# A change to a kernel

A Trainium2 kernel in Tile. Each change is traced through the code before it is run; then its result is given, and at the end why.

## The inputs

From the reference program:

~~~python
D_MODEL = 1024
BATCH = 1
SEQ = 256
DEPTH = 2
N_A_LAYERS = max(1, DEPTH // 2)
N_B_LAYERS = DEPTH - N_A_LAYERS
D_RNN = 1536
N_RNN_BLOCKS = 16
RNN_BLOCK = D_RNN // N_RNN_BLOCKS
CONV_WIDTH = 4
RGLRU_C = 8.0
D_FF = -(-8 * D_MODEL // (3 * 256)) * 256
N_HEADS = 16
N_KV_GROUPS = 4
HEADS_PER_GROUP = N_HEADS // N_KV_GROUPS
D_QK = 96
D_V = 64
ROPE_DIMS = D_QK // 4
ROPE_THETA = 500000.0
CMP_BLOCK = 32
CMP_STRIDE = 16
CMP_HIDDEN = 256
SEL_BLOCK = 64
SEL_TOPK = 8
WINDOW = 512
Q_BLOCK = 128
N_BRANCH = 3
EPS = 1e-6
DEPTH_2 = 1
CHUNK = 64
N_PREV_CHUNKS = 8
BAND = (N_PREV_CHUNKS + 1) * CHUNK
HEAD_DIM = 64
H_A = 8
H_B = 4
V_DIM_B = 2 * HEAD_DIM
W_A = H_A * HEAD_DIM
QK_B = H_B * 2 * HEAD_DIM
W_B = H_B * V_DIM_B
REL_CLIP = 128
N_REL = 2 * REL_CLIP + 1
ROT_DIM = HEAD_DIM // 4
D_FF_2 = 4 * D_MODEL
LN_EPS = 1e-5
RMS_EPS = 1e-5
NEG_INF = -1e30
DEEPNORM_ALPHA = (2.0 * DEPTH_2) ** 0.25
DEEPNORM_BETA = (8.0 * DEPTH_2) ** -0.25
N_GATES = 2
def setup_inputs(seed=0):
    out = dict(first_inputs(seed))
    for name, value in second_inputs(seed + 1).items():
        if name != "x":
            out[name + "_2"] = value
    return out
def setup_inputs(seed=0):
    import zlib
    import numpy as np
    out = dict(_drawn_inputs(seed))
    spreads = {}
    factors = {'norm_g': 3.971,
     'a_conv_b': 3.758,
     'a_b_ra': 8.0,
     'a_b_ix': 8.0,
     'kv_norm_g': 8.0,
     'cmp_pos_k': 8.0,
     'cmp_pos_v': 12.178,
     'b_gate_bias': 52.41,
     'b_gate_2': 6.33,
     'rel_bias_2': 2.995,
     'lambda_q1_2': 8.0,
     'lambda_k1_2': 8.0,
     'lambda_q2_2': 46.568,
     'lambda_k2_2': 36.936,
     'subln_g_2': 5.672,
     'ln1_b_2': 2.708,
     'ln2_b_2': 2.798}
    for name, (base, spread) in spreads.items():
        noise = np.random.default_rng([zlib.crc32(name.encode()), seed]).standard_normal(out[name].shape)
        drawn = base * np.exp(spread * noise) if base else spread * noise
        out[name] = __import__('jax').numpy.asarray(drawn.astype(out[name].dtype))
    for name, factor in factors.items():
        out[name] = (out[name] * factor).astype(out[name].dtype)
    return out
~~~

## The kernel

This version passes the check below. Parts that the changes do not touch are left out, as marked.

~~~python
from contextlib import ExitStack
import numpy as np
import concourse.bass as bass
import concourse.tile as tile
from concourse import mybir
F32 = mybir.dt.float32
F32R = mybir.dt.float32r
I32 = mybir.dt.int32
AF = mybir.ActivationFunctionType
ALU = mybir.AluOpType
AX = mybir.AxisListType
PSUM = bass.MemoryType.PSUM
P = 128
T = 256
DM = 1024
KD = 8
DR = 1536
NR = 12
DFF = 2816
# ... lines 20 to 26 stand in the diff
NEG = -1.0e30
EPS1 = 1e-6
EPS2 = 1e-5
ALPHA = 2.0 ** 0.25
PW = 1024
QK_SCALE = 96.0 ** -0.5
HM = 72
CV = {}
_cv_n = 0
def _cv(name, n):
    global _cv_n
    CV[name] = _cv_n
    _cv_n += n
for _n, _w in (
    ("g00", 8), ("g01", 8), ("g10", 8), ("g11", 8), ("gkv", 8), ("gfin", 8),
    ("l1g", 8), ("l1b", 8), ("l2g", 8), ("l2b", 8),
    ("cw", 48), ("cb", 12), ("bra", 12), ("bix", 12), ("lam", 12),
# ... lines 44 to 49 left out
for _n, _w in (("ident", 128), ("tri", 128), ("cos", 256), ("sin", 256), ("cmk", 32), ("cm01", 32)):
# ... lines 51 to 56 left out
def _proj_cols(base, h0):
    rope = np.concatenate([base + _perm96(h)[1] for h in range(h0, h0 + 4)])
    r0 = np.concatenate([base + _perm96(h)[0] for h in (h0, h0 + 1)])
    r1 = np.concatenate([base + _perm96(h)[0] for h in (h0 + 2, h0 + 3)])
    return rope, r0, r1
def stream_order():
    o = []
    km = lambda n: o.extend([(n, i) for i in range(4)])
    km("win_k")
    o.extend([("win", j) for j in (4, 5, 6, 7, 8, 9, 12, 13)])
    o.extend([("gra", 0), ("gix", 0), ("win", 10), ("win", 11), ("gra", 1), ("gix", 1), ("win", 14), ("win", 15),
              ("gra", 2), ("gix", 2), ("win", 16), ("win", 17), ("gra", 3), ("gix", 3), ("win", 18), ("win", 19),
              ("win", 20), ("win", 21), ("wout", 0), ("wout", 1), ("win", 22), ("win", 23)])
    o.extend([("wout", k) for k in range(2, 12)])
    def ffn(l):
        km(f"gu{l}_k")
        for f in range(2, NF):
            o.extend([(f"gu{l}", f), (f"gu{l}", NF + f)])
            if f >= 3:
                o.append((f"dn{l}", f - 3))
        o.extend([(f"dn{l}", f) for f in range(NF - 3, NF)])
    ffn(0)
    km("kv_k")
    o.append(("kv", "vc1"))
    km("v1")
    o.extend([("kv", n) for n in ("ks_rope", "ks_r0", "ks_r1", "kw_rope", "kw_r0", "kw_r1")])
    o.extend([("w1k", i) for i in range(8)])
    o.extend([("w1v", i) for i in range(4)])
    for g in range(4):
        o.extend([("q", g, n) for n in range(3)])
    o.extend([("wo", k) for k in range(8)])
    ffn(1)
    km("qb_k")
    o.extend([("in2", j) for j in range(16, 20)])
    km("vb")
    o.extend([("in2", j) for j in range(0, 8)])
    km("va")
    o.extend([("in2", 24 + j) for j in range(8)])
    o.extend([("in2", 32), ("wab", 0), ("in2", 33), ("wab", 1)])
    for m in range(2, 8):
        o.extend([("wo2", m - 2), ("in2", 32 + m), ("wab", m)])
    o.extend([("wo2", 6), ("wo2", 7)])
    km("f1_k")
    o.extend([("f1", 4), ("f1", 5)])
# ... lines 101 to 117 stand in the diff
    kv = d["kv_w"]
    kc = _proj_cols(0, 0)
    ks = _proj_cols(640, 0)
    kw = _proj_cols(1280, 0)
    kvc = {
        "kc_rope": kc[0], "kc_r0": kc[1], "kc_r1": kc[2],
        "vc0": 384 + np.arange(128), "vc1": 512 + np.arange(128),
        "ks_rope": ks[0], "ks_r0": ks[1], "ks_r1": ks[2],
        "kw_rope": kw[0], "kw_r0": kw[1], "kw_r1": kw[2],
    }
    wv1 = np.concatenate([kv[:, 1024:1280], kv[:, 1664:1920]], 1)
    wq = d["b_w_q"][0]
    in2 = d["w_in_2"][0]
    pk = np.concatenate([np.arange(32, 96), np.arange(0, 32)])
    w1k = d["cmp_w1_k"].reshape(32, 96, 256)[:, pk, :]
    w1v = d["cmp_w1_v"].reshape(16, 128, 256)
    ar = lambda j: np.arange(j * 128, j * 128 + 128)
    def mo(w, cols):
        k = w.shape[0] // 128
        return w[:, cols].reshape(k, 128, 128).transpose(1, 0, 2).reshape(128, k * 128)
    def kmaj(w, cl, i):
        x = np.concatenate([w[i * 256:(i + 1) * 256, c] for c in cl], 1)
        return x.reshape(2, 128, 512).transpose(1, 0, 2).reshape(128, 1024)
    def band(wb, g):
# ... lines 142 to 144 left out
        return np.concatenate([dn[128 * a:128 * a + 128, 128 * b:128 * b + 128] for b, a in BANDS], 1)
    for idx, key in enumerate(order):
        t = key[0]
        if t == "win_k":
            a = kmaj(w_in, [ar(j) for j in range(4)], key[1])
        elif t == "win":
            a = mo(w_in, ar(key[1]))
        elif t == "gra":
            a = band(d["a_w_ra"][0], key[1])
        elif t == "gix":
            a = band(d["a_w_ix"][0], key[1])
        elif t == "wout":
            a = d["a_w_out"][0][key[1] * 128:(key[1] + 1) * 128]
        elif t in ("gu0_k", "gu1_k"):
            a = kmaj(d["ffn_w_gu"][int(t[2])], [ar(0), ar(NF), ar(1), ar(NF + 1)], key[1])
        elif t in ("gu0", "gu1"):
            a = mo(d["ffn_w_gu"][int(t[2])], ar(key[1]))
        elif t in ("dn0", "dn1"):
            a = d["ffn_w_down"][int(t[2])][key[1] * 128:(key[1] + 1) * 128]
        elif t == "kv_k":
            a = kmaj(kv, [kvc[n] for n in ("kc_rope", "vc0", "kc_r0", "kc_r1")], key[1])
        elif t == "kv":
            a = mo(kv, kvc[key[1]])
        elif t in ("v1", "vb", "va"):
            w = {"v1": wv1, "vb": in2[:, 2560:3072], "va": in2[:, 1024:1536]}[t]
            a = w[key[1] * 256:(key[1] + 1) * 256].reshape(2, 128, 512).transpose(1, 0, 2).reshape(128, 1024)
        elif t == "w1k":
            a = w1k[key[1] * 4:key[1] * 4 + 4].transpose(1, 0, 2).reshape(96, 1024)
        elif t == "w1v":
            a = w1v[key[1] * 4:key[1] * 4 + 4].transpose(1, 0, 2).reshape(128, 1024)
        elif t == "q":
            a = mo(wq, _proj_cols(0, 4 * key[1])[key[2]])
        elif t == "wo":
            a = d["b_w_o"][0][key[1] * 128:(key[1] + 1) * 128]
        elif t == "qb_k":
            a = kmaj(in2, [ar(12 + j) for j in range(4)], key[1])
        elif t == "in2":
            a = mo(in2, ar(key[1]))
        elif t == "wab":
            a = np.concatenate([mo(d["w_branch_a_2"][0], ar(key[1])), mo(d["w_branch_b_2"][0], ar(key[1]))], 1)
        elif t == "wo2":
            a = d["w_out_2"][0][key[1] * 128:(key[1] + 1) * 128]
        elif t == "f1_k":
            a = kmaj(d["w_ff1_2"][0], [ar(j) for j in range(4)], key[1])
        elif t == "f1":
# ... lines 190 to 197 stand in the diff
    return out.reshape(n // 2, P, 2 * PW)
BANDS = ((0, 0), (0, 1), (1, 0), (1, 1), (1, 2), (2, 1), (2, 2))
def pack_small(d):
    cv = np.zeros((P, _cv_n), np.float32)
    def put(name, a):
        a = np.asarray(a, np.float32)
        if a.ndim == 1:
            a = a.reshape(-1, 128).T if a.size >= 128 else a[:, None]
        cv[:a.shape[0], CV[name]:CV[name] + a.shape[1]] = a
    for l in range(2):
        for j in range(2):
            put(f"g{l}{j}", d["norm_g"][l, j])
    put("gkv", d["kv_norm_g"])
# ... lines 211 to 213 left out
    put("l2g", d["ln2_g_2"][0])
    put("l2b", d["ln2_b_2"][0])
    put("cw", d["a_conv_w"][0].reshape(4, 12, 128).transpose(2, 0, 1).reshape(128, 48))
    put("cb", d["a_conv_b"][0])
    put("bra", d["a_b_ra"][0].reshape(-1))
    put("bix", d["a_b_ix"][0].reshape(-1))
# ... lines 220 to 223 left out
    cv[:, CV["tiny"]] = 1e-30
    cv[:, CV["hpi"]] = np.pi / 2
    inv2 = np.float32(500000.0) ** (-np.arange(0, 16, 2, dtype=np.float32) / np.float32(16))
    for u in (0, 64):
        cv[u:u + 8, CV["invf"]] = inv2
        cv[u + 8:u + 16, CV["invf"]] = inv2
        cv[u:u + 8, CV["sgn2"]] = -1.0
        cv[u + 8:u + 16, CV["sgn2"]] = 1.0
    for j in range(4):
        cv[32 * j:32 * j + 32, CV["bmask"] + j] = 0.5
    cb = np.zeros((P, _cb_n), np.float32)
    q = np.arange(128)
    cb[:, CB["ident"]:CB["ident"] + 128] = np.eye(128)
    cb[:, CB["tri"]:CB["tri"] + 128] = np.where(q[None, :] <= q[:, None], 0.0, NEG)
    inv = np.float32(500000.0) ** (-np.arange(12, dtype=np.float32) * np.float32(2) / np.float32(24))
    ang = (np.arange(T, dtype=np.float32)[None, :] * inv[:, None]).astype(np.float64)
    for j in range(4):
# ... lines 241 to 246 left out
        cb[32 * j:32 * j + 32, CB["cos"]:CB["cos"] + T] = c
        cb[32 * j:32 * j + 32, CB["sin"]:CB["sin"] + T] = s
    for qt in range(2):
        ok = (np.arange(NC)[None, :] * 16 + 31) <= (q[:, None] + 128 * qt)
        cb[:, CB["cmk"] + 16 * qt:CB["cmk"] + 16 * qt + NC] = np.where(ok, 0.0, NEG)
        cb[:, CB["cm01"] + 16 * qt:CB["cm01"] + 16 * qt + NC] = np.where(ok, 1.0, 0.0)
    pk = np.concatenate([np.arange(32, 96), np.arange(0, 32)])
    posk = np.ascontiguousarray(d["cmp_pos_k"][:, pk].T)
    posv = np.concatenate([d["cmp_pos_v"].T, d["cmp_pos_v"].T], 0)
    w2k = np.zeros((P, 2, 128), np.float32)
    src = d["cmp_w2_k"].reshape(2, 128, 96).transpose(1, 0, 2)
    w2k[:, :, 0:64] = src[:, :, 32:96]
    w2k[:, :, 96:128] = src[:, :, 0:32]
    w2v = d["cmp_w2_v"].reshape(2, 128, 64).transpose(1, 0, 2)
    wg = d["b_w_q"][0][:, 1536:1584].reshape(8, 128, 48).transpose(1, 0, 2)
    rel = d["rel_bias_2"][0]
    ext = np.concatenate([np.repeat(rel[:, 256:257], 127, 1), rel[:, ::-1]], 1)
    win = np.lib.stride_tricks.sliding_window_view(ext[:, :383], 256, axis=1)
    bias = win[:, ::-1, :].transpose(1, 0, 2)
    lamv = np.broadcast_to(
# ... lines 267 to 273 stand in the diff
    def __init__(self, g):
        self.g = g
        self.done = False
    def step(self):
        if not self.done:
            try:
                next(self.g)
            except StopIteration:
                self.done = True
class _Locks:
    def __init__(self):
        self.n = {}
    def hold(self, name, cap=1, n=1):
        while self.n.get(name, 0) + n > cap:
            yield
        self.n[name] = self.n.get(name, 0) + n
    def drop(self, name, n=1):
        self.n[name] -= n
class Build:
    locks = _Locks
    RAWB = 4
    SPB = 6
    LA = 4
    LAD = 3
    def __init__(self, ctx, tc, aps, dbg=None):
        self.tc = tc
# ... lines 300 to 306 stand in the diff
        self.hi_i = self.lo_i = 0
        self.pool_lo = set()
        self.pos = 0
        self.gens = []
        mk = lambda name, bufs=1, **k: ctx.enter_context(tc.tile_pool(name=name, bufs=bufs, **k))
        self.cp = mk("consts")
        self.wp = mk("weights")
        self.hp = mk("stream")
        self.psp = mk("psum", space=PSUM)
    def dump(self, name, src, rows=None):
        k = "dbg_" + name
        if k in self.ap:
            self.nc.sync.dma_start(self.ap[k], src)
    def spawn(self, g):
        h = _Gen(g)
        self.gens.append(h)
        return h
    def tick(self):
        for h in list(self.gens):
            h.step()
        self.gens = [h for h in self.gens if not h.done]
    def ensure(self, h):
        n = 0
        while not h.done:
            self.tick()
            n += 1
            assert n < 1000, "stuck"
    def _dma_to(self, c):
        n = (len(self.order) + 1) // 2
        while self.dma_i <= min(c, n - 1):
            i = self.dma_i
            t = self.wp.tile([P, 2, PW], F32, tag="raw", name=f"raw{i}", bufs=self.RAWB)
            src = self.ap["ws"][i].rearrange("p (a n) -> p a n", a=2)
            if i < 2:
                c = 4 if i == 0 else 2
                w = 2 * PW // c
                for a in range(c):
                    o = a * w
                    self.nc.sync.dma_start(t.rearrange("p a n -> p (a n)")[:, o:o + w],
                                           self.ap["ws"][i][:, o:o + w])
# ... lines 347 to 350 left out
    def _dims(self, key):
        if key[0] == "w1k":
            return 96, PW
        if key[0] in ("gra", "gix"):
            return P, 896
        return P, PW
    def _hi_to(self, i):
        while self.hi_i <= min(i, len(self.order) - 1):
            j = self.hi_i
            self._dma_to(j // 2)
            r, n = self._dims(self.order[j])
            src = self.raw[j // 2][:r, j & 1, :n]
            hi = self.wp.tile([P, PW], F32R, tag="whi", name=f"whi{j}", bufs=self.SPB)
            for s in self._parts(j, n):
                self.nc.scalar.activation(hi[:r, s], src[:, s], AF.Copy)
            self.sp[j] = hi
            self.hi_i += 1
    def _lo_to(self, i):
        while self.lo_i <= min(i, len(self.order) - 1):
            j = self.lo_i
            self._hi_to(j)
            r, n = self._dims(self.order[j])
# ... lines 373 to 375 left out
            eng = self.nc.gpsimd if self.order[j] in self.pool_lo else self.nc.vector
            for s in self._parts(j, n):
                eng.tensor_tensor(lo[:r, s], src[:, s], hi[:r, s].bitcast(F32), ALU.subtract)
            self.sp[j] = (hi, lo)
            self.lo_i += 1
    def _parts(self, j, n):
        c = 2 if j < 2 else 1
        return [slice(a * n // c, (a + 1) * n // c) for a in range(c)]
    def take(self, key):
        i = self.pos
        assert self.order[i] == key, (self.order[i], key)
        self.pos += 1
        self._dma_to((i + self.LA) // 2 + self.LAD)
        self._hi_to(i + self.LA)
        self._lo_to(i + self.LA - 1)
        return self.sp.pop(i)
    def bank(self, i, cols=512, name="ps"):
        return self.psp.tile([P, cols], F32, tag=f"b{i}", name=f"{name}_b{i}", bufs=1)
    def mm(self, out, lhsT, rhs, start, stop):
        self.nc.tensor.matmul(out, lhsT, rhs, start=start, stop=stop, skip_group_check=True)
    def mm3(self, out, w, a, start, stop):
        (wh, wl), (ah, al) = w, a
        self.mm(out, wh, ah, start, False)
        self.mm(out, wh, al, False, False)
        self.mm(out, wl, ah, False, stop)
    def blk(self, w, b):
        s = slice(b * 128, (b + 1) * 128)
        return w[0][:, s], w[1][:, s]
    def m_outer(self, key, out, act, kn=8, w=None, b0=0):
        if w is None:
            w = self.take(key)
        for k in range(kn):
            self.mm3(out, self.blk(w, b0 + k), act(k), k == 0, k == kn - 1)
            if k % 4 == 3:
                self.tick()
    def k_first(self, name, outs, act):
        for i in range(4):
            w = self.take((name, i))
            for kk in range(2):
                k = 2 * i + kk
                for m in range(4):
                    out, first = outs[m]
                    self.mm3(out, self.blk(w, kk * 4 + m), act(k), first and k == 0, k == 7)
                self.tick()
    def k_outer(self, key, accs, act, first, last):
        w = self.take(key)
        for m in range(8):
            out, st = accs[m]
            self.mm3(out, self.blk(w, m), act, first and st, last)
            if m % 4 == 3:
                self.tick()
    def accs_pairs(self, banks):
        ts = [self.bank(b, name="acc") for b in banks]
        out = []
        for m in range(8):
            out.append((ts[m // 2][:, (m & 1) * T:(m & 1) * T + T], m & 1 == 0))
        return ts, out
    def col(self, name, j=0, n=1, rows=slice(0, P)):
        c = CV[name] + j
        return self.cv[rows, c:c + n]
    def load_consts(self):
        nc, ap = self.nc, self.ap
        cp = self.cp
        self.hT = self.hp.tile([P, KD, T], F32, name="hT")
        for i in range(4):
            nc.scalar.dma_start(self.hT[:, 2 * i:2 * i + 2], ap["x"][:, 2 * i:2 * i + 2])
            if i == 0:
                self.cv = cp.tile([P, _cv_n], F32, name="cv")
                nc.scalar.dma_start(self.cv, ap["cv"])
        self.cb = cp.tile([P, _cb_n], F32, name="cb")
        nc.scalar.dma_start(self.cb, ap["cb"])
        cbs = lambda n, w: self.cb[:, CB[n]:CB[n] + w]
        self.ident = cbs("ident", 128)
# ... lines 449 to 451 left out
    def load_consts2(self):
# ... lines 453 to 458 left out
        tri = self.cb[:, CB["tri"]:CB["tri"] + 128]
# ... lines 460 to 465 left out
    def newton(self, pool, v, n, name):
        nc = self.nc
        t = pool.tile([P, n], F32, tag=f"nw_t{n}", name=name + "_t", bufs=2)
        y = pool.tile([P, n], F32, tag=f"nw_y{n}", name=name + "_y", bufs=2)
        nc.vector.tensor_scalar(t.bitcast(I32), v.bitcast(I32), 1, None, ALU.logical_shift_right)
        nc.vector.tensor_scalar(y.bitcast(I32), t.bitcast(I32), -1, 0x5F3759DF, ALU.mult, ALU.add)
        for _ in range(3):
            nc.vector.tensor_tensor(t, y, y, ALU.mult)
            nc.vector.scalar_tensor_tensor(t, t, -0.5, v, ALU.mult, ALU.mult)
            nc.vector.scalar_tensor_tensor(y, t, 1.5, y, ALU.add, ALU.mult)
        return y
    def colsum(self, ps, c0, s):
        for tt in range(2):
            self.mm(ps[:, c0 + tt:c0 + tt + 1], s[:, tt * 128:(tt + 1) * 128], self.ones[:, 0:1], True, True)
    def diag(self, colt, name):
        out = []
        for tt in range(2):
            dg = self.sm.tile([P, P], F32, tag="diag", name=f"{name}{tt}", bufs=4)
            self.nc.vector.tensor_scalar(dg, self.ident, colt[:, tt:tt + 1], None, ALU.mult)
            out.append(dg)
        return out
    def bcast(self, ps, c0, dgs):
        for tt in range(2):
            self.mm(ps[:, c0 + tt * 128:c0 + tt * 128 + 128], self.ones, dgs[tt], True, True)
    def fold(self, s2, name):
        s = self.sm.tile([P, T], F32, tag="fold", name=name, bufs=2)
        self.nc.gpsimd.tensor_tensor(s, s2[:, 0], s2[:, 1], ALU.add)
        return s
    def rms_stats(self, s, bank, eps, res, name, wait=0):
        nc = self.nc
        for _ in range(wait):
            yield
        ps = self.bank(bank, name=name)
        self.colsum(ps, 0, s)
        v = self.sm.tile([P, 2], F32, tag="var", name=name + "v", bufs=2)
        nc.vector.tensor_scalar(v, ps[:, 0:2], 1.0 / DM, eps, ALU.mult, ALU.add)
        rc = self.newton(self.sm, v, 2, name)
        c = self.sm.tile([P, 2], F32, tag="rcol", name=name + "c", bufs=2)
        nc.vector.tensor_copy(c, rc)
        dgs = self.diag(c, name + "d")
        for _ in range(4):
# ... lines 507 to 510 left out
        r = self.sm.tile([P, T], F32, tag="rrow", name=name + "r", bufs=2)
        nc.scalar.activation(r, ps2[:, 0:T], AF.Copy)
        res["col"], res["row"] = c, r
    def split_act(self, hi, lo, src, g):
        nc = self.nc
        nc.scalar.activation(hi, src, AF.Copy, scale=g)
        nc.vector.scalar_tensor_tensor(lo, src, g, hi.bitcast(F32), ALU.mult, ALU.subtract)
    def act_pair(self, name):
        return [self.hp.tile([P, KD, 258], F32R, tag=t, name=name + t, bufs=1) for t in ("xh", "xl")]
    def residual(self, accs, gname, name, scale_in=None):
        nc = self.nc
        xh, xl = self.act_pair(name)
        tot = self.sm.tile([P, 2, T], F32, tag="sqs", name=name + "s", bufs=1)
        def evac(b):
            if accs is not None and b < 4:
                hs = self.hT[:, 2 * b:2 * b + 2]
                nc.vector.tensor_tensor(hs, accs[b].rearrange("p (a t) -> p a t", a=2), hs, ALU.add)
        evac(0)
        for b in range(4):
            hs = self.hT[:, 2 * b:2 * b + 2]
            if accs is None:
                self._hi_to(b)
            evac(b + 1)
            for k in (2 * b, 2 * b + 1):
                self.split_act(xh[:, k, 0:T], xl[:, k, 0:T], self.hT[:, k], self.col(gname, k))
            if accs is None:
                self._lo_to(b)
            if b == 0:
                nc.scalar.activation(tot, hs, AF.Square)
            else:
                sq = self.sm.tile([P, 2, T], F32, tag="sq", name=f"{name}q{b}", bufs=2)
# ... lines 542 to 546 left out
    def recurrent(self, ctx):
        nc, tc = self.nc, self.tc
        pool = ctx.enter_context(tc.tile_pool(name="rg", bufs=1))
        V = nc.vector
# ... lines 551 to 555 left out
        hst = self.spawn(self.rms_stats(s, 7, EPS1, st, "st0", wait=5))
# ... lines 557 to 587 left out
        def gate_chain(pss, g, hold):
            c0 = 3 * g
            t2 = pool.tile([P, 3, T], F32, tag="t2", name=f"t2_{g}", bufs=4)
# ... lines 591 to 648 left out
        def gates(g, banks):
# ... lines 650 to 653 left out
            for n, half in (("gra", 0), ("gix", 1)):
                w = self.take((n, g))
                for i, (o, k) in enumerate(BANDS):
                    first = i == 0 or BANDS[i - 1][0] != o
                    last = i == 6 or BANDS[i + 1][0] != o
# ... lines 659 to 686 left out
        ts = accs = None
        def out_step(c):
            nonlocal ts, accs
            if ts is None:
                ts, accs = self.accs_pairs((4, 6, 7, 0))
# ... lines 692 to 701 left out
        V = self.nc.vector
# ... lines 703 to 739 left out
    def ffn(self, l, accs_in, gname, ctx, mb, ab):
        nc, tc = self.nc, self.tc
        V = nc.vector
# ... lines 743 to 745 left out
        hst = self.spawn(self.rms_stats(s, mb[3], EPS1, st, f"stf{l}", wait=6))
# ... lines 747 to 749 left out
        a_out, hs = {}, {}
# ... lines 751 to 771 left out
        ts, accs = None, None
        def down(f):
            nonlocal ts, accs
            if ts is None:
                ts, accs = self.accs_pairs(ab)
            self.ensure(hs[f])
            self.k_outer((f"dn{l}", f), accs, a_out.pop(f), f == 0, f == NF - 1)
# ... lines 779 to 788 left out
    def nsa(self, accs_in, ctx):
        nc, tc = self.nc, self.tc
        V = nc.vector
# ... lines 792 to 799 left out
        posk = pool.tile([96, 32], F32, name="posk")
        posv = pool.tile([P, 32], F32, name="posv")
        w2k = pool.tile([P, 2, 128], F32, name="w2k")
        w2v = pool.tile([P, 2, 64], F32, name="w2v")
# ... lines 804 to 812 left out
        hst = self.spawn(self.rms_stats(s, 7, EPS1, st, "stk", wait=6))
# ... lines 814 to 834 left out
        b2 = self.bank(2)
# ... lines 836 to 860 left out
                    t = pool.tile([P, 8, 60], F32, tag="blk", name=f"blk{h}{q}", bufs=2)
# ... lines 862 to 870 left out
                t = pool.tile([P, 8, 60], F32, tag="blk", name=f"blkv{h}", bufs=2)
# ... lines 872 to 918 left out
        for i in range(8):
            w = self.take(("w1k", i))
            for j in range(4):
                l = 4 * i + j
                ws = slice(j * 256, j * 256 + 256)
# ... lines 924 to 933 left out
        for i in range(4):
            w = self.take(("w1v", i))
            for j in range(4):
                l = 4 * i + j
                ws = slice(j * 256, j * 256 + 256)
# ... lines 939 to 1060 left out
        def soft(yb, xb, h):
            g, j = h // 4, h % 4
            sm = pool.tile([P, 2, 384], F32, tag="sm", name=f"sm{h}", bufs=3)
# ... lines 1064 to 1134 left out
        def transp(h):
            self.ensure(hsm[h])
            sm = pts.pop(h)
# ... lines 1138 to 1180 left out
        ts = None
        for kind, i in tail:
# ... lines 1183 to 1188 left out
            else:
                if ts is None:
                    ts, accs = self.accs_pairs((0, 1, 2, 3))
# ... lines 1192 to 1252 left out
        nc.scalar.activation(self.cos2, t, AF.Sin, bias=self.col("hpi"), scale=-1.0)
# ... lines 1254 to 1257 left out
        V = nc.vector
# ... lines 1259 to 1266 left out
    def mixer2(self, accs_in, ctx, keep):
        nc, tc = self.nc, self.tc
        V = nc.vector
# ... lines 1270 to 1287 left out
        hst = self.spawn(self.rms_stats(s, 3, EPS1, st, "stb", wait=6))
# ... lines 1289 to 1297 left out
        b2 = lambda t, r=slice(0, P): t[r].unsqueeze(1).to_broadcast([r.stop - r.start, 2, T])
# ... lines 1299 to 1369 left out
        def soft(ps, mask, name):
            sm = pool.tile([P, 384], F32, tag="sm2", name="sm" + name, bufs=5)
# ... lines 1372 to 1388 left out
        bias = {}
# ... lines 1390 to 1392 left out
                t = pool.tile([P, T], F32, tag="bias", name=f"bias{h}", bufs=2)
# ... lines 1394 to 1404 left out
        def unit_a(h):
# ... lines 1406 to 1410 left out
            sm, mx, sums = soft(ps, bias.pop(h), f"a{h}")
# ... lines 1412 to 1436 left out
            self.mm(o[r, 128:256], va[:, 1, v], pt[:, 256:384], False, True)
            lk.drop("pt")
            yield
            if h % 2:
# ... lines 1441 to 1443 left out
                nc.scalar.activation(oh, o[:, 0:T], AF.Copy)
                V.tensor_tensor(ol, o[:, 0:T], oh.bitcast(F32), ALU.subtract)
                oa[p] = (oh, ol)
                lk.drop("b4")
        def unit_b(h):
            sl = []
            yield from lk.hold("sm", 5, 2)
            for u in range(2):
# ... lines 1452 to 1454 left out
                sl.append(soft(ps, self.mb, f"b{h}{u}"))
# ... lines 1456 to 1459 left out
            (s1, _, d1), (s2, _, d2) = sl
# ... lines 1461 to 1463 left out
            for i, c in ((0, slice(0, 128)), (1, slice(128, 384))):
                V.tensor_scalar(s2[:, c], s2[:, c], d2[:, i:i + 1], None, ALU.mult)
                V.scalar_tensor_tensor(s1[:, c], s1[:, c], d1[:, i:i + 1], s2[:, c], ALU.mult, ALU.add)
            yield from wait(2)
            self.dump(f"w{h}", s1)
            self.dump(f"s2{h}", s2)
            yield from lk.hold("pt", 2)
            yield from lk.hold("b3")
            pt = transposed(s1, f"b{h}")
            lk.drop("b3")
            lk.drop("sm", 2)
# ... lines 1475 to 1478 left out
            v = slice(128 * h, 128 * h + 128)
            self.mm(o[:, 0:128], pt[:, 0:128], vb[:, 0, v], True, True)
            self.mm(o[:, 128:256], pt[:, 128:256], vb[:, 0, v], True, False)
            self.mm(o[:, 128:256], pt[:, 256:384], vb[:, 1, v], False, True)
            lk.drop("pt")
            yield
            on = pool.tile([P, 2, 128], F32, tag="on", name=f"on{h}", bufs=2)
            ss = pool.tile([P, 2], F32, tag="ss", name=f"ss{h}", bufs=2)
            for i in (1, 0):
                nc.scalar.activation(on[:, i], o[:, 128 * i:128 * i + 128], AF.Square, accum_out=ss[:, i:i + 1])
            yield
            V.tensor_scalar(ss, ss, 1.0 / 128, EPS2, ALU.mult, ALU.add)
            r = self.newton(pool, ss, 2, f"nb{h}")
            yield from wait(2)
            for i in range(2):
                nc.scalar.activation(on[:, i], o[:, 128 * i:128 * i + 128], AF.Copy, scale=r[:, i:i + 1])
            lk.drop("b5")
            yield from wait(2)
            self.dump(f"on{h}", on)
            yield from lk.hold("b3")
            ps = self.bank(3, name="obT")
            for i in range(2):
                nc.tensor.transpose(ps[:, 128 * i:128 * i + 128], on[:, i], self.ident)
# ... lines 1502 to 1507 left out
            nc.scalar.activation(ov(oh), src, AF.Copy, scale=sub)
            V.scalar_tensor_tensor(ov(ol), src, sub, ov(oh.bitcast(F32)), ALU.mult, ALU.subtract)
            lk.drop("b3")
            ob[h] = (oh, ol)
        def gate_evac(ps, j):
# ... lines 1513 to 1515 left out
            for a in range(2):
                k = 2 * j + a
                nc.scalar.activation(th[:, k], th[:, k], AF.Tanh, bias=hbg[:, k:k + 1], scale=0.5)
        self.dump("vb", vb)
        self.dump("qb", qb)
        self.dump("kb", kb)
        self.dump("cos2", self.cos2)
        self.dump("sin2", self.sin2)
        self.dump("nlam", self.nlam)
        hu, hgt, hqk, hva = [], [], [], []
        start = lambda u: hu.append(self.spawn(u))
        gbs = {}
        def gate_tile(pos):
# ... lines 1529 to 1532 left out
            if a:
                hgt.append(self.spawn(gate_evac(gbs[0], j)))
# ... lines 1535 to 1540 left out
        hqk.extend(hp[nrope:])
        start(unit_b(2))
        start(unit_a(0))
        hva.append(self.v_proj("va", (6, 7), act, va, st, hst))
        start(unit_a(1))
        start(unit_b(3))
        hres = self.spawn(resid2())
# ... lines 1548 to 1551 left out
        for h in hu + hgt + [hres]:
            self.ensure(h)
        mg, hm = {}, {}
        for p in range(4):
            self.dump(f"oah{p}", oa[p][0].bitcast(F32))
            self.dump(f"obh{p}", ob[p][0].bitcast(F32))
# ... lines 1558 to 1560 left out
        def merge_gen(gs, m):
# ... lines 1562 to 1565 left out
            nc.scalar.activation(tb, tb, AF.Tanh, bias=hbg[:, 8 + m:9 + m], scale=0.5)
            while m not in mps:
                yield
            ps = mps.pop(m)
# ... lines 1570 to 1576 left out
            nc.scalar.activation(h, t[:, 0], AF.Copy)
            yield
            V.tensor_tensor(l, t[:, 0], h.bitcast(F32), ALU.subtract)
            mg[m] = (h, l)
        def merge(m):
            gs = self.bank(2 + 2 * (m & 1), name="gs")
            self.m_outer(("in2", 32 + m), gs[:, 0:T], act)
            hm[m] = self.spawn(merge_gen(gs, m))
            w = self.take(("wab", m))
# ... lines 1586 to 1589 left out
        ts = None
        def out_step(k):
            nonlocal ts, accs
            if ts is None:
                ts, accs = self.accs_pairs((0, 1, 6, 7))
            self.ensure(hm[k])
            self.k_outer(("wo2", k), accs, mg.pop(k), k == 0, k == 7)
        accs = None
# ... lines 1598 to 1604 left out
        return ts
    def ln_stats(self, s1, s2, bank, eps, res, name, wait=0):
        nc = self.nc
        for _ in range(wait):
            yield
        V = nc.vector
        ps = self.bank(bank, name=name)
        self.colsum(ps, 0, s1)
        self.colsum(ps, 2, s2)
        m = self.sm.tile([P, 4], F32, tag="lnm", name=name + "m", bufs=2)
        V.tensor_scalar(m, ps[:, 0:4], 1.0 / DM, None, ALU.mult)
        v = self.sm.tile([P, 2], F32, tag="var", name=name + "v", bufs=2)
        V.tensor_tensor(v, m[:, 0:2], m[:, 0:2], ALU.mult)
        V.tensor_tensor(v, m[:, 2:4], v, ALU.subtract)
        V.tensor_scalar(v, v, 0.0, eps, ALU.max, ALU.add)
        dm = self.diag(m, name + "a")
        r = self.newton(self.sm, v, 2, name)
        dr = self.diag(r, name + "b")
        for _ in range(4 if wait else 0):
            yield
        ps2 = self.bank(bank, name=name)
        self.bcast(ps2, 0, dm)
        self.bcast(ps2, T, dr)
        yield
        o = self.sm2.tile([P, 2, T], F32, tag="lnrow", name=name + "r", bufs=1)
        nc.scalar.activation(o, ps2.rearrange("p (a t) -> p a t", a=2), AF.Copy)
        res["mu"], res["r"] = o[:, 0], o[:, 1]
    def ffn2(self, accs_in, ctx):
        nc, tc = self.nc, self.tc
        V = nc.vector
        pool = ctx.enter_context(tc.tile_pool(name="f2", bufs=1))
        self.sm2 = pool
        ag = pool.tile([P, 16], F32, name="ag")
        V.tensor_scalar(ag, self.col("l1g", 0, 16), ALPHA, None, ALU.mult)
        zh, zl = self.act_pair("z")
        for i, n in enumerate(("l1g", "l1b")):
            c = self.col(n, 0, 8)
            nc.scalar.activation(zh[:, :, 256 + i:257 + i], c.unsqueeze(2), AF.Copy)
            V.tensor_tensor(zl[:, :, 256 + i:257 + i], c.unsqueeze(2), zh[:, :, 256 + i:257 + i].bitcast(F32), ALU.subtract)
        y = self.hT
        s1 = self.sm2.tile([P, 2, T], F32, tag="s1", name="ln1s1", bufs=1)
        s2 = self.sm.tile([P, 2, T], F32, tag="sqs", name="ln1s2", bufs=1)
        def evac(b):
            if b < 4:
                ys = y[:, 2 * b:2 * b + 2]
                V.scalar_tensor_tensor(ys, ys, 2.0 * ALPHA, accs_in[b].rearrange("p (a t) -> p a t", a=2), ALU.mult, ALU.add)
        evac(0)
        for b in range(4):
            ys = y[:, 2 * b:2 * b + 2]
            evac(b + 1)
            for k in (2 * b, 2 * b + 1):
                self.split_act(zh[:, k, 0:T], zl[:, k, 0:T], y[:, k], self.col("l1g", k))
            if b == 0:
                nc.scalar.activation(s2, ys, AF.Square)
            else:
                sq = self.sm.tile([P, 2, T], F32, tag="sq", name=f"l1q{b}", bufs=2)
                nc.scalar.activation(sq, ys, AF.Square)
                nc.gpsimd.tensor_tensor(s1, y[:, 0:2] if b == 1 else s1, ys, ALU.add)
                V.tensor_tensor(s2, s2, sq, ALU.add)
        self.dump("y1", y)
        f1 = self.fold(s1, "l1f1")
        f2 = self.fold(s2, "l1f2")
        act = lambda k: (zh[:, k], zl[:, k])
        st = {}
        hst = self.spawn(self.ln_stats(f1, f2, 0, 4.0 * EPS2, st, "ln1", wait=7))
# ... lines 1670 to 1675 stand in the diff
            gb = pool.tile([P, 2], F32, tag="gb", name=f"gb{f}", bufs=6)
            V.tensor_copy(gb, ps[:, 256:258])
            t = pool.tile([P, T], F32, tag="t", name=f"t{f}", bufs=6)
            V.scalar_tensor_tensor(t, st["mu"], gb[:, 0:1], ps[:, 0:T], ALU.mult, ALU.subtract)
            V.scalar_tensor_tensor(t, t, -1.0, st["r"], ALU.mult, ALU.mult)
# ... lines 1681 to 1690 stand in the diff
            h_out[f] = (h, l)
        for f in range(4):
            hs[f] = self.spawn(chain(fb[f], f))
        def resid():
            while not hst.done:
                yield
            for b in range(4):
                ys = y[:, 2 * b:2 * b + 2]
                bc = lambda t: t.unsqueeze(1).to_broadcast([P, 2, T])
                nc.gpsimd.tensor_tensor(ys, ys, bc(st["mu"]), ALU.subtract)
                yield
                nc.gpsimd.tensor_tensor(ys, ys, bc(st["r"]), ALU.mult)
                yield
# ... lines 1704 to 1781 stand in the diff
            self.sm = top.enter_context(tc.tile_pool(name="sm", bufs=1))
            self._dma_to(0)
            self.load_consts()
            self._dma_to(self.RAWB - 1)
            with ExitStack() as c:
                acc = self.recurrent(c)
            self.cos2 = self.cp.tile([P, T], F32, name="cos2")
            self.sin2 = self.cp.tile([P, T], F32, name="sin2")
            self.nlam = self.cp.tile([P, 1], F32, name="nlam")
            with ExitStack() as c:
                self.load_consts2()
                pl = c.enter_context(tc.tile_pool(name="rp", bufs=1))
                self.lambda2(pl)
                hr = self.spawn(self.rope2(pl))
                acc = self.ffn(0, acc, "g01", c, (0, 1, 2, 3), (4, 5, 6, 7))
                self.ensure(hr)
            with ExitStack() as c:
                acc = self.nsa(acc, c)
            with ExitStack() as c:
                acc = self.ffn(1, acc, "g11", c, (4, 5, 6, 7), (0, 1, 2, 3))
            with ExitStack() as c:
                acc = self.mixer2(acc, c, None)
            with ExitStack() as c:
                self.ffn2(acc, c)
        assert self.pos == len(self.order)
def build(tc, aps):
    with ExitStack() as ctx:
        b = Build(ctx, tc, aps)
        with tc.manual_schedule():
            b.run()
def _arrays(inputs):
    d = {k: np.asarray(v) for k, v in inputs.items()}
    a = pack_small(d)
    a["ws"] = pack_stream(d)
    a["x"] = np.ascontiguousarray(d["x"][0].T.reshape(8, 128, 256).transpose(1, 0, 2))
    return a
def kernel(**inputs):
    import concourse.bacc as bacc
    from concourse.bass_utils import run_bass_kernel_spmd
# ... lines 1821 to 1829 stand in the diff
~~~

## The check

Each version is built for the chip and then run in the instruction-level simulator with its race detector on. The run must end, and the outputs must be finite and agree with the reference within bounds. A version can fail by a data race, a semaphore race, a deadlock, NaN or inf, wrong values, a read of memory that it has not written, or a refusal by the build. The simulator fills memory that was never written with NaN and refuses most reads of bytes that still belong to an earlier tile. Tile gives a tile its slot at its first write; tiles of one tag take their slots in the order in which the code first writes them, while other ready work may be reordered; a deadlock over slots is found when the kernel is built.

## Change 1, to the kernel above

~~~diff
--- before.py
+++ after.py
@@ -20,7 +20,7 @@
 NF = 22
 DFF2 = 4096
 NF2 = 32
-NFK = 8
+NFK = 3
 NH = 16
 NG = 4
 NC = 15
@@ -101,17 +101,10 @@
     for f in range(6, NF2):
         o.append(("f2", f - 6))
         o.append(("f1", f))
-    done = NF2 - 6
-    assert done >= NF2 - NFK
-    return o
-def stream_order2():
-    o = stream_order()
-    cut = [i for i, k in enumerate(o) if k[0] == "f2" and k[1] >= NF2 - NFK]
-    o = [k for i, k in enumerate(o) if i not in set(cut)]
-    o.extend([("f2m", m) for m in range(8)])
+    o.extend([("f2", f) for f in range(NF2 - 6, NF2)])
     return o
 def pack_stream(d):
-    order = stream_order2()
+    order = stream_order()
     n = len(order) + (len(order) & 1)
     out = np.zeros((n // 2, P, 2, PW), np.float32)
     w_in = d["a_w_in"][0]
@@ -190,8 +183,6 @@
             a = mo(d["w_ff1_2"][0], ar(key[1]))
         elif t == "f2":
             a = d["w_ff2_2"][0][key[1] * 128:(key[1] + 1) * 128]
-        elif t == "f2m":
-            a = mo(d["w_ff2_2"][0][(NF2 - NFK) * 128:], ar(key[1]))
         else:
             raise KeyError(key)
         out[idx // 2, :a.shape[0], idx & 1, :a.shape[1]] = a
@@ -267,7 +258,8 @@
         np.concatenate([d["lambda_q1_2"][0], d["lambda_k1_2"][0], d["lambda_q2_2"][0], d["lambda_k2_2"][0]]), (P, 256))
     pos = np.broadcast_to(d["positions_2"].reshape(1, T), (P, T))
     c = np.ascontiguousarray
-    return dict(cv=cv, cb=cb, posk=posk, posv=c(posv), w2k=w2k.reshape(P, 256), w2v=c(w2v).reshape(P, 128),
+    l2rows = np.broadcast_to(np.concatenate([d["ln2_g_2"][0], d["ln2_b_2"][0]]), (P, 2 * DM))
+    return dict(l2rows=c(l2rows), cv=cv, cb=cb, posk=posk, posv=c(posv), w2k=w2k.reshape(P, 256), w2v=c(w2v).reshape(P, 128),
                 wg=c(wg).reshape(P, 384), bias=c(bias).reshape(P, 2048), lamv=c(lamv), pos=c(pos).astype(d["positions_2"].dtype))
 class _Gen:
     __slots__ = ("g", "done")
@@ -300,7 +292,7 @@
         self.nc = tc.nc
         self.ap = aps
         self.dbg = dbg or {}
-        self.order = stream_order2()
+        self.order = stream_order()
         self.raw = {}
         self.sp = {}
         self.dma_i = 0
@@ -1670,6 +1662,8 @@
         fb = [self.bank(b, name="f") for b in (2, 3, 4, 5)]
         self.k_first("f1_k", [(t[:, 0:258], True) for t in fb], act)
         h_out, hs = {}, {}
+        gB = pool.tile([P, 2, DM], F32, name="gB")
+        nc.gpsimd.dma_start(gB, self.ap["l2rows"].rearrange("p (a n) -> p a n", a=2))
         def chain(ps, f):
             while not hst.done:
                 yield
@@ -1681,10 +1675,8 @@
             yield
             nc.scalar.activation(t, t, AF.Relu, bias=gb[:, 1:2])
             nc.scalar.activation(t, t, AF.Square)
-            n = 10 if f < NF2 - NFK else 1
-            tag = "h" if n > 1 else f"h{f}"
-            h = pool.tile([P, T], F32R, tag=tag + "h", name=f"hh{f}", bufs=8 if n > 1 else 1)
-            l = pool.tile([P, T], F32R, tag=tag + "l", name=f"hl{f}", bufs=8 if n > 1 else 1)
+            h = pool.tile([P, T], F32R, tag="hh", name=f"hh{f}", bufs=8)
+            l = pool.tile([P, T], F32R, tag="hl", name=f"hl{f}", bufs=8)
             nc.scalar.activation(h, t, AF.Copy)
             yield
             V.tensor_tensor(l, t, h.bitcast(F32), ALU.subtract)
@@ -1704,78 +1696,81 @@
                 for k in (2 * b, 2 * b + 1):
                     nc.scalar.activation(y[:, k], y[:, k], AF.Identity, bias=ag[:, 8 + k:9 + k], scale=ag[:, k:k + 1])
         hres = self.spawn(resid())
+        ub = [6, 7, 4, 5]
         def up(f):
-            ps = self.bank(6 + (f & 1), name="f")
+            ps = self.bank(ub[f % 4], name="f")
             self.m_outer(("f1", f), ps[:, 0:258], act)
             hs[f] = self.spawn(chain(ps, f))
         up(4)
         up(5)
-        ts, accs = None, None
-        amap = [(0, 0), (0, 1), (1, 0), (1, 1), (2, 0), (3, 0), (4, 0), (5, 0)]
+        acc = None
+        def prod(tt, hf, w, h, first, last):
+            s, c = slice(tt * P, tt * P + P), slice(hf * 512, hf * 512 + 512)
+            o = acc[tt][hf]
+            self.mm(o, h[0][:, s], w[0][:, c], first, False)
+            self.mm(o, h[1][:, s], w[0][:, c], False, False)
+            self.mm(o, h[0][:, s], w[1][:, c], False, last)
         def down(f):
-            nonlocal ts, accs
+            nonlocal acc
             self.ensure(hs[f])
-            if ts is None:
-                ts = [self.bank(b, name="acc") for b in range(6)]
-                accs = [(ts[b][:, h * T:h * T + T], h == 0) for b, h in amap]
-            self.k_outer(("f2", f), accs, h_out.pop(f), f == 0, False)
+            if acc is None:
+                self.ensure(hs[1])
+                acc = [[self.bank(b, name="acc") for b in bs] for bs in ((0, 1), (2, 3))]
+            w = self.take(("f2", f))
+            h = h_out.pop(f)
+            for tt in range(2):
+                for hf in range(2):
+                    prod(tt, hf, w, h, f == 0, False)
+                self.tick()
+        def add_resid(k):
+            for tt in range(2):
+                o = acc[tt][k // 4][:, (k % 4) * P:(k % 4) * P + P]
+                self.mm(o, y[:, k, tt * P:tt * P + P], self.ident, False, False)
         for f in range(6, NF2):
-            if f - 6 < NF2 - NFK:
-                down(f - 6)
+            down(f - 6)
             up(f)
+            if f == 15:
+                self.ensure(hres)
+                self.dump("ax1", y)
+            if 16 <= f < 24:
+                add_resid(f - 16)
+        for f in range(NF2 - 6, NF2 - NFK):
+            down(f)
+        ws = []
         for f in range(NF2 - NFK, NF2):
             self.ensure(hs[f])
-        self.ensure(hres)
-        self.dump("ax1", y)
-        s1 = self.sm2.tile([P, T], F32, tag="t1", name="t1", bufs=1)
-        s2 = self.sm2.tile([P, T], F32, tag="t2", name="t2", bufs=1)
-        zg = pool.tile([P, KD, T], F32, name="zg")
-        def fin(m0, n):
-            ys = y[:, m0:m0 + n]
-            b = amap[m0][0]
-            V.tensor_tensor(ys, ts[b][:, 0:n * T].rearrange("p (a t) -> p a t", a=n), ys, ALU.add)
-            for m in range(m0, m0 + n):
-                sq = self.sm.tile([P, T], F32, tag="sq", name=f"l2q{m}", bufs=2)
-                nc.scalar.activation(sq, y[:, m], AF.Square)
-                if m == 1:
-                    V.tensor_tensor(s1, y[:, 0], y[:, 1], ALU.add)
-                    V.tensor_tensor(s2, s2, sq, ALU.add)
-                elif m == 0:
-                    V.tensor_copy(s2, sq)
-                else:
-                    V.tensor_tensor(s1, s1, y[:, m], ALU.add)
-                    V.tensor_tensor(s2, s2, sq, ALU.add)
-            yield
-            for m in range(m0, m0 + n):
-                nc.scalar.activation(zg[:, m], y[:, m], AF.Copy, scale=self.col("l2g", m))
-        hf = []
-        for m in range(8):
-            w = self.take(("f2m", m))
-            for i in range(NFK):
-                self.mm3(accs[m][0], self.blk(w, i), h_out[NF2 - NFK + i], False, i == NFK - 1)
-                if i == 3:
+        def norm(tt, bs, hf=None):
+            for i in ((0, 1) if hf is None else (hf,)):
+                V.bn_stats(bs[:, i], acc[tt][i])
+        def finish(tt, bs):
+            mv = pool.tile([P, 2], F32, name=f"mv{tt}")
+            V.bn_aggr(mv, bs)
+            o = pool.tile([P, DM], F32, name=f"o{tt}")
+            ve = pool.tile([P, 1], F32, name=f"ve{tt}")
+            V.tensor_scalar(ve, mv[:, 1:2], EPS2, None, ALU.add)
+            r = self.newton(pool, ve, 1, f"ln2{tt}")
+            for i in range(2):
+                c = slice(512 * i, 512 * i + 512)
+                V.scalar_tensor_tensor(o[:, c], acc[tt][i], mv[:, 0:1], gB[:, 0, c], ALU.subtract, ALU.mult)
+                yield
+            for i in range(2):
+                c = slice(512 * i, 512 * i + 512)
+                V.scalar_tensor_tensor(o[:, c], o[:, c], r, gB[:, 1, c], ALU.mult, ALU.add)
+                nc.sync.dma_start(self.ap["out"][tt * P:tt * P + P, c], o[:, c])
+                yield
+        stats = [pool.tile([P, 2, 6], F32, name=f"bs{tt}") for tt in range(2)]
+        for tt in range(2):
+            for hf in range(2):
+                for i in range(NFK):
+                    f = NF2 - NFK + i
+                    if len(ws) == i:
+                        ws.append(self.take(("f2", f)))
+                    prod(tt, hf, ws[i], h_out[f], False, i == NFK - 1)
                     self.tick()
-            if m >= 4:
-                hf.append(self.spawn(fin(m, 1)))
-            elif m & 1:
-                hf.append(self.spawn(fin(m - 1, 2)))
+                V.bn_stats(stats[tt][:, hf], acc[tt][hf])
+            hf = self.spawn(finish(tt, stats[tt]))
             self.tick()
-        for h in hf:
-            self.ensure(h)
-        st2 = {}
-        for _ in self.ln_stats(s1, s2, 7, EPS2, st2, "ln2"):
-            pass
-        mr = self.sm2.tile([P, T], F32, tag="mr", name="mr", bufs=1)
-        V.scalar_tensor_tensor(mr, st2["mu"], -1.0, st2["r"], ALU.mult, ALU.mult)
-        for b in range(4):
-            c = pool.tile([P, 2, T], F32, tag="fc", name=f"fc{b}", bufs=2)
-            for a in range(2):
-                k = 2 * b + a
-                nc.scalar.activation(c[:, a], mr, AF.Identity, bias=self.col("l2b", k), scale=self.col("l2g", k))
-            zs = zg[:, 2 * b:2 * b + 2]
-            V.tensor_tensor(zs, zs, st2["r"].unsqueeze(1).to_broadcast([P, 2, T]), ALU.mult)
-            (nc.gpsimd if b == 1 else V).tensor_tensor(zs, zs, c, ALU.add)
-            nc.sync.dma_start(self.ap["out"][:, 2 * b:2 * b + 2], zs)
+        self.ensure(hf)
     def run(self):
         nc, tc = self.nc, self.tc
         with ExitStack() as top:
@@ -1821,9 +1816,9 @@
     arrays = _arrays(inputs)
     nc = bacc.Bacc("TRN2", target_bir_lowering=False, num_devices=1)
     aps = {k: nc.dram_tensor(k + "_in", v.shape, mybir.dt.from_np(v.dtype), kind="ExternalInput").ap() for k, v in arrays.items()}
-    aps["out"] = nc.dram_tensor("out_t", (P, KD, T), F32, kind="ExternalOutput").ap()
+    aps["out"] = nc.dram_tensor("out_t", (T, DM), F32, kind="ExternalOutput").ap()
     with tile.TileContext(nc) as tc:
         build(tc, aps)
     r = run_bass_kernel_spmd(nc, [{k + "_in": v for k, v in arrays.items()}], core_ids=[0])
     o = np.asarray(r.results[0]["out_t"])
-    return np.ascontiguousarray(o.transpose(1, 0, 2).reshape(DM, T).T)[None]
+    return o[None]
~~~

### Trace

1. The hunks, in diff order.
 - `NFK` goes from 8 to 3.
 - `stream_order2` is removed. `stream_order` now ends with f2 chunks 26 to 31, and key "f2m" disappears from the packer.
 - `pack_small` gains `l2rows`, shape (128, 2048).
 - `self.order` now comes from `stream_order()`.
 - `gB` [P,2,1024] is loaded on the gpsimd queue.
 - Tags "hh"/"hl" get 8 buffers for every f.
 - `up` rotates over banks 6,7,4,5. `acc` takes banks 0 to 3, with tokens as rows.
 - `add_resid` puts the residual through the PE.
 - A bn_stats/bn_aggr tail replaces `fin`, the second `ln_stats`, `zg`, `mr` and `fc`.
 - The output becomes (T, DM).

2. Stream order. Does every `take` meet `self.order[i] == key`? After ("f1",4) and ("f1",5), the list holds ("f2", f-6), ("f1", f) for f=6..31, then f2 26..31. The kernel calls `up(4)`, `up(5)`, then at f=6 takes f2 0 and f1 6, and at f=31 takes f2 25 and f1 31. `range(NF2 - 6, NF2 - NFK)` is 26, 27, 28. The tail takes 29, 30, 31 while `len(ws) == i`, only on the tt=0, hf=0 pass. The two sequences agree, and the final assert on `self.pos` holds. The length also stays the same: eight f2 keys return and eight f2m keys go.

3. Weight slots at the tail. `ws` keeps three (hi, lo) pairs alive through four passes, and "whi" has `SPB` = 6 slots. The take of f2 29 asks `_hi_to(i+4)`, clipped to the last index, so all remaining tiles are f2 29, 30, 31. Nothing follows that could wait for one of those slots.

4. Activation slots. "hh" has 8. At f=14, `down(8)` pops h8 and chain 14 comes later; live tiles are about h8 to h14, so 7. Tile h8 takes h0's slot, and h0's last reader is `down(0)`, emitted before `up(6)`. The slot for h31 is that of h23, last read in `down(23)` at f=29. h29 to h31 sit until the end with no later tile wanting them. No wait turns back on itself.

5. Banks at the start of the accumulation. Could `acc` take a bank that still has an unemitted reader? Bank 0 last served `ln_stats`, and every chain waits on `hst.done`. `down(0)` runs `ensure(hs[0])`, so `hst` has finished. Bank 1 held the mixer's accumulator, read by `evac(b)` at the top of `ffn2`. Banks 2 and 3 are `fb[0]` and `fb[1]`: `self.ensure(hs[1])` precedes the allocation. That added line closes it.

6. Banks of `up`. 4%4=0 gives bank 6, 5 gives 7, 6 gives bank 4, 7 gives bank 5. Banks 4 and 5 held `fb[2]` and `fb[3]`. Chains 0 to 3 have the same number of yields after `hst.done` and step in the same ticks, so chains 2 and 3 have emitted their reads along with chain 0. For f=12 the bank is 6, last used by f=8. Chain 8 reads `ps` in its first step (`V.tensor_copy(gb, ps[:, 256:258])` and the first scalar_tensor_tensor), and several `self.tick()` calls in `down` and `m_outer` pass in between. The PE therefore waits only on reads already in the Vector queue.

7. Accumulation bits. `prod` with `first` True for f=0 issues one start matmul on each of four distinct banks, each 512 fp32 columns by 128 tokens. By the Trainium skill's PSUM page, a start clears the bits of its own 2 KiB bank only, and matmuls without it add where the bit is set. The start output covers the whole bank, so the bits are set everywhere before `add_resid`, whose 128-column slices use start False. No other start touches banks 0 to 3 afterwards: `up` stays on 4 to 7.

8. Product shapes. `h[0][:, s]` is [128 ff rows, 128 tokens] and `w[0][:, c]` is [128 ff rows, 512 features], so lhsT.T @ rhs is tokens by features. The three products are hi·hi, lo·hi, hi·lo, as in `mm3`. The f2 chunk is rows f·128 of `w_ff2_2`, 1024 columns, matching `PW`.

9. Residual. Is `y` final before the PE reads it? `resid` is ensured at f=15, and `add_resid(k)` runs at f=16..23 for k=0..7. The operand `y[:, k, tokens]` as lhsT with `self.ident` gives y transposed: tokens by the 128 features of block k. Its place is `acc[tt][k // 4]`, columns (k%4)·128, which is feature 128k. Each k is added once for each tt. Both operands are F32, as in `colsum` and `bcast`, so the dtype pairing is consistent. The old code added the same `y` (alpha times the first normalised output) on the Vector engine.

10. Who writes `gB`? `l2rows` concatenates ln2 gain and bias over 128 rows and is in the dict that `_arrays` returns; `kernel` makes an input named by each key. The DMA fills [P,2,1024] whole, and Tile orders the Vector reads after it. gB[:,0] is the gain, gB[:,1] the bias, used as multiply and add respectively.

11. Tail statistics. `stats[tt][:, hf]` is [P,6] from a 512-wide PSUM row. Both halves are written before `finish(tt)` calls `bn_aggr`. The PSUM read follows the `stop` product of that bank, a dependency Tile records. Mean and population variance over 1024 features give the same normalisation as before; `EPS2` is added, and `newton` runs on a [P,1] tile with its own tags `nw_t1`/`nw_y1`. How `bn_stats` checks its arguments is not printed; 512 columns is one bank and the [P,2,6] shape carries six values for each chunk.

12. `finish` operands. The first scalar_tensor_tensor has one PSUM tensor (`acc`), one SBUF tensor (`gB`) and a [P,1] scalar; the Trainium skill's PSUM page allows one PSUM tensor input on VectorE. The result is (acc-mean)·g, then times r plus bias. All SBUF operands start at partition 0. No GpSimd instruction touches PSUM.

13. Completion. `hf` is reused as loop variable and then as handle; the spawn comes after the inner loop, so its value is the generator. Only the tt=1 handle is ensured. Could tt=0's stores be lost? `finish(0)` has four yields; one tick follows its spawn and six more run in tt=1's passes, so it ends before `ensure`. If `o`, `mv` or `bs` shared one slot by variable name, every reader of the tt=0 tile is emitted before the tt=1 writer, so no cycle arises there either.

14. Space and output. Per partition, h/l shrink from 32 KiB to 16 KiB; `zg` 8, `fc` 4 and `t1`, `t2`, `mr` 3 go; `gB` 8 and two `o` 8 come. The total falls. Four DMAs write rows tt·128 and columns i·512 of (256, 1024), covering it once; `o[None]` is (1, 256, 1024).

15. Forecast. The riskiest new access is the start matmul into banks 2 and 3, closed by `self.ensure(hs[1])`; next is the unensured tt=0 finish, closed by the seven ticks. What remains open is only the builder's acceptance of bn_stats/bn_aggr operands. The version is expected to pass.

Verdict before the run: it passes the check (chance of passing: 83 in 100).

### Result

The version passed the check.

## Why change 1 passed

A near version deadlocked:

~~~text
DeadlockException: Deadlock detected!
Tile f_b2_11101 (needed by I-11106, InstMatmult from kernel.py::387) is waiting for a slot of tag 'b2' of pool 'psum' (bufs=1); all of that tag's slots are held by f_b2_10947.
Tile raw148_11264 (needed by I-11265, InstDMACopy from kernel.py::340) is waiting for a slot of tag 'raw' of pool 'weights' (bufs=4); all of that tag's slots are held by raw144_10865, raw145_10979, raw146_11037, raw147_11131.
If the tiles on a line above must be live at the same time, raise bufs= for their tag or give some of them another tag.
  line 1819, in kernel: with tile.TileContext(nc) as tc:
~~~

From that version to this one:

~~~diff
--- before.py
+++ after.py
@@ -1697,5 +1697,5 @@
                     nc.scalar.activation(y[:, k], y[:, k], AF.Identity, bias=ag[:, 8 + k:9 + k], scale=ag[:, k:k + 1])
         hres = self.spawn(resid())
-        ub = [2, 3, 4, 5]
+        ub = [6, 7, 4, 5]
         def up(f):
             ps = self.bank(ub[f % 4], name="f")
@@ -1715,5 +1715,6 @@
             self.ensure(hs[f])
             if acc is None:
-                acc = [[self.bank(b, name="acc") for b in bs] for bs in ((0, 1), (6, 7))]
+                self.ensure(hs[1])
+                acc = [[self.bank(b, name="acc") for b in bs] for bs in ((0, 1), (2, 3))]
             w = self.take(("f2", f))
             h = h_out.pop(f)
~~~

The likeliest break is `up(4)`, which runs before the first chains can read. `hst` needs 13 steps: 7 waits, then four yields before the broadcast, one after it. `k_first` gives 8 ticks, so its `bcast` matmuls are issued at step 12, inside `up(5)`, after all of `up(4)`. Chains 0 to 3 read their banks only once `hst.done`, at step 13, in `self.ensure(hs[0])`.

`ub = [6, 7, 4, 5]` puts `up(4)` and `up(5)` in banks 6 and 7, which no chain holds. `up(6)` and `up(7)`, in banks 4 and 5, come after `down(0)` has ensured chain 0, and chains 1 to 3 step in the same ticks.

In the near version `up(4)` took bank 2. The message shows a matmul's `f_b2_11101` waiting for `f_b2_10947`, likely `fb[0]`. Its chain needs `st`, whose `bcast` stands behind that matmul on the tensor queue: a cycle. The `raw148` line is likely a consequence. The rule, from the message and the stated slot behaviour: a one-buffer tag frees only after its holder's last reader. The cycle was found at build, so nothing reached a chip. Before the change `up` used `6 + (f & 1)`, which protected it.

The trace in hindsight. The forecast was right. Step 6 decided it, by giving bank 6 for f=4 and 7 for f=5, but it did not say that both run before `hst` ends, which is the real danger. Step 5, "That added line closes it", is false: chain 1 has the same yields as chain 0 and finishes in the same tick, so `self.ensure(hs[0])` already covers bank 3. Step 15 repeats this with "closed by `self.ensure(hs[1])`". The remaining counts hold on recount: 32 f2 keys, seven ticks against five needed steps, a falling space total. Step 11 left the `bn_stats` and `bn_aggr` operands to the builder; the result settles that they build and give accepted values in the simulator.

To carry over. When PSUM banks are reassigned among interleaved generators, count the ticks to find whether the old tile's reader is emitted before the new tile's first matmul, and whether that reader needs a matmul queued behind it.
